# A change to a kernel

A Trainium2 kernel in raw Bass. Each change is traced through the code before it is run; then its result is given, and at the end why.

## The inputs

From the reference program:

~~~python
D_MODEL = 1024
BATCH = 1
SEQ = 512
DEPTH = 1
MEM_LEN = 256
MIX_W = 512
N_BRANCH = 3
CONV_K = 3
SB_HEADS = 8
SB_HEAD_DIM = MIX_W // SB_HEADS
SB_BLOCK = 128
RWKV_HEADS = 8
RWKV_HEAD = MIX_W // RWKV_HEADS
DECAY_LORA = 64
ICLR_LORA = 64
GATE_LORA = 128
VRES_LORA = 32
DECAY_SCALE = math.exp(-0.5)
CA_HEADS = 4
CA_HEAD_DIM = D_MODEL // CA_HEADS
FFN_DIM = 2816
FFN_CONV_K = 3
RMS_EPS = 1e-6
GN_EPS = 64e-5
CONV_COLS = 3 * MIX_W
SB_COLS = 3 * MIX_W
GATE_COLS = N_BRANCH * D_MODEL
RWKV_COLS = 3 * MIX_W + DECAY_LORA + ICLR_LORA + GATE_LORA
COMB_COLS = CONV_COLS + SB_COLS + GATE_COLS + RWKV_COLS
OFF_SB = CONV_COLS
OFF_GATE = OFF_SB + SB_COLS
OFF_RWKV = OFF_GATE + GATE_COLS
HEAD_DIM = 64
FOX_HEADS = 8
NSA_HEADS = 8
NSA_KV_GROUPS = 2
NSA_REP = NSA_HEADS // NSA_KV_GROUPS
CMP_BLOCK = 32
CMP_STRIDE = 16
CMP_HIDDEN = 256
SLC_BLOCK = 64
SLC_TOPK = 16
WINDOW = 512
Q_BLOCK = 128
REL_BUCKETS = 32
REL_MAX_DIST = 128
D_FF = 4 * D_MODEL
NEG_INF = -1e30
def setup_inputs(seed=0):
    out = dict(first_inputs(seed))
    for name, value in second_inputs(seed + 1).items():
        if name != "x":
            out[name + "_2"] = value
    return out
def setup_inputs(seed=0):
    import zlib
    import numpy as np
    out = dict(_drawn_inputs(seed))
    spreads = {}
    factors = {'k_k': 8.0,
     'lnx_w': 8.0,
     'lnx_b': 8.0,
     'gate_b': 8.0,
     'norm_ca': 8.0,
     'norm_mem': 8.0,
     'norm_ffn': 4.832,
     'ffn_conv_b': 4.404,
     'g_attn_2': 3.433,
     'cmp_pe_k_2': 6.316}
    for name, (base, spread) in spreads.items():
        noise = np.random.default_rng([zlib.crc32(name.encode()), seed]).standard_normal(out[name].shape)
        drawn = base * np.exp(spread * noise) if base else spread * noise
        out[name] = jnp.asarray(drawn.astype(out[name].dtype))
    for name, factor in factors.items():
        out[name] = (out[name] * factor).astype(out[name].dtype)
    return out
~~~

## The kernel

This version passes the check below. Parts that the changes do not touch are left out, as marked.

~~~python
import math
from contextlib import ExitStack
import numpy as np
import concourse.bass as bass
from concourse import mybir
P = 128
T = 512
NT = T // P
D = 1024
KD = D // P
MEM = 256
W = 512
NW = W // P
F = 2816
NF = F // P
HD = 64
HEADS = 8
# ... lines 18 to 20 left out
XN_HI, XN_LO = 55, 63
MIX_SCALE = 72
SECOND_SCALE = 72
NC_CMP = (T - 32) // 16 + 1
# ... lines 25 to 34 left out
PHASES = {
# ... lines 36 to 56 left out
VEC_AT = {}
# ... lines 58 to 73 left out
class Core:
# ... lines 75 to 85 left out
        self.arena = sb("arena", [P, TILES, T])
        self.parts = [nc.alloc_sbuf_tensor_at(f"arena_parts_{i}", [P, min(8, TILES - i), T], F32R, offset=base + i * T * 4)
                      for i in range(0, TILES, 8)]
# ... lines 89 to 100 left out
        self.cols = [blocks * P for n, blocks in PHASES.values() for _ in range(n)]
    def c(self, name, lo=0, n=None):
        at = CONST_AT[name] + lo
        return self.const[:, at:at + (n if n else dict(CONSTS)[name] - lo)]
    def v(self, name, i):
        return self.vec[:, VEC_AT[name] + i:VEC_AT[name] + i + 1]
    def sem(self, name):
        self.stage_sems.append(self.nc.alloc_semaphore(name))
        return self.stage_sems[-1]
    def pool_dma_sem(self, name):
        return self.nc.alloc_semaphore(name)
    def part(self, tile, lo=0, hi=T):
        return self.parts[tile // 8][:, tile % 8, lo:hi]
    def pair(self, hi, lo, tile):
        return self.part(hi + tile), self.part(lo + tile)
    def load_weights(self, sp, phase, lo, hi):
        src, cols, g0 = self.dram["w_" + phase], PHASES[phase][1] * P, self.loaded
# ... lines 118 to 144 left out
    def split_hi(self, act, g):
# ... lines 146 to 150 left out
        cols = self.cols[g]
        act.activation(self.w_hi[:, g % 2, 0:cols], self.raw[:, g % 2, 0:cols], ACT.Copy).then_inc(self.hi_ready, 1)
    def split_lo(self, dve, g):
# ... lines 154 to 156 left out
        cols = self.cols[g]
# ... lines 158 to 167 left out
    def weights(self, g, lo, hi):
        return self.w_hi[:, g % 2, lo:hi], self.w_lo[:, g % 2, lo:hi]
def product(pe, out, left, right, start, stop):
    pe.matmul(out, left[0], right[0], start=start, stop=False)
    pe.matmul(out, left[0], right[1], start=False, stop=False)
    return pe.matmul(out, left[1], right[0], start=False, stop=stop)
# ... lines 174 to 183 left out
def pe_gemm(core, pe, n, kc, rhs, ps, width=T, lowered=None):
# ... lines 185 to 206 left out
class Split:
    def __init__(self, core, name, src, parts, gain=None):
        self.core, self.src, self.parts, self.gain = core, src, parts, gain
        self.upper, self.lowered = core.sem(name + "_upper"), core.sem(name + "_lowered")
    def hi(self, act, k):
        scale = 1.0 if self.gain is None else self.gain(k)
        act.activation(self.parts(k)[0], self.src(k), ACT.Copy, scale=scale).then_inc(self.upper, 1)
    def lo(self, dve, k):
        hi, lo = self.parts(k)
        dve.wait_ge(self.upper, k + 1)
        if self.gain is None:
            dve.tensor_tensor(lo, self.src(k), hi.bitcast(F32), ALU.subtract).then_inc(self.lowered, 1)
        else:
            dve.scalar_tensor_tensor(lo, self.src(k), self.gain(k), hi.bitcast(F32), ALU.mult, ALU.subtract).then_inc(self.lowered, 1)
class TokenScale:
    def __init__(self, core, name, squares, bank, to, diagonal, column, width=T):
        self.core, self.squares, self.bank, self.to = core, squares, bank, to
# ... lines 224 to 236 left out
    def mean(self, dve):
        dve.wait_ge(self.summed, 1)
        dve.tensor_scalar(self.inverse, self.bank[:, 0:self.tiles], 1.0 / D, RMS_EPS, ALU.mult, ALU.add).then_inc(self.mean_ready, 1)
# ... lines 240 to 247 left out
    def place(self, dve, inverse):
        dve.tensor_tensor(self.diagonal.rearrange("p (n t) -> p n t", t=P),
                          self.core.c("ident").unsqueeze(1).broadcast_to([P, self.tiles, P]),
                          inverse.unsqueeze(2).broadcast_to([P, self.tiles, P]), ALU.mult).then_inc(self.diagonal_ready, 1)
    def spread_out(self, pe):
        pe.wait_ge(self.diagonal_ready, 1)
        pe.matmul(self.bank[:, 0:self.width], self.core.c("ones"), self.diagonal, start=True, stop=True).then_inc(self.spread, 1)
    def keep(self, act):
        act.wait_ge(self.spread, 1)
        act.activation(self.to, self.bank[:, 0:self.width], ACT.Copy).then_inc(self.ready, 1)
def h_split(core, name, gain, parts=None):
    return Split(core, name, lambda k: core.h[:, k, :], parts or (lambda k: core.pair(XN_HI, XN_LO, k)), lambda k: core.v(gain, k))
def pe_by_token(core, pe, groups, width, rhs, tiles, bank):
    per = core.cols[core.used] // width
    for q in range(groups):
        core.wait_weights(pe, core.used)
        for b in range(per):
            k = q * per + b
            x = rhs(k)
            for i in range(tiles):
                for lo in range(0, width, T):
                    n = min(T, width - lo)
                    mm = product(pe, bank(i, lo // T)[:, 0:n], (x[0][:, i * P:(i + 1) * P], x[1][:, i * P:(i + 1) * P]),
                                 core.weights(core.used, b * width + lo, b * width + lo + n), k == 0, k == groups * per - 1)
        mm.then_inc(core.groups_done, 1)
        core.used += 1
def setup_stage(core):
    nc, dram = core.nc, core.dram
    parts = 4
    per = KD // parts
    vec_in = core.sem("vec_in")
    const_in, wa_in, g_in = core.sem("const_in"), core.sem("wa_lora_in"), core.sem("g_lora_in")
    x_in = [core.sem(f"x_in{n}") for n in range(parts)]
# ... lines 281 to 283 left out
    with nc.Block() as block:
        @block.sync
        def _(sp):
            for n in range(2):
                sp.dma_start(core.h[:, n * per:(n + 1) * per, :], dram["x_t"][:, n * per:(n + 1) * per, :]).then_inc(x_in[n], 16)
            core.load_weights(sp, "proj", 0, 2)
            for n in range(2, parts):
                sp.dma_start(core.h[:, n * per:(n + 1) * per, :], dram["x_t"][:, n * per:(n + 1) * per, :]).then_inc(x_in[n], 16)
            sp.dma_start(core.const[:], dram["const"]).then_inc(const_in, 16)
            core.load_weights(sp, "proj", 2, RING)
            core.preloaded["proj"] = RING
        @block.scalar
        def _(act):
# ... lines 297 to 300 left out
            for n in range(parts):
                act.wait_ge(x_in[n], 16)
                for k in range(n * per, (n + 1) * per):
                    split.hi(act, k)
# ... lines 305 to 311 left out
        def _(dve):
# ... lines 313 to 318 left out
            for n in range(parts):
# ... lines 320 to 326 left out
def proj_stage(core):
# ... lines 328 to 331 left out
    value = core.arena[:, 34:38, :]
# ... lines 333 to 336 left out
    with ExitStack() as ctx:
        ps = ctx.enter_context(nc.psum_tensor("proj_ps", [P, 4, T], F32))
        ps_v = ctx.enter_context(nc.psum_tensor("proj_ps_v", [P, NT, T], F32))
        scale = TokenScale(core, "mix_in", [core.arena[:, 40 + n, :] for n in range(2)], ps_v[:, 0, :], scale_at,
                           core.arena[:, 71, :], 56)
        with nc.Block() as block:
            @block.sync
            def _(sp):
                core.stream(sp, "proj")
            @block.tensor
            def _(pe):
                x = lambda k: core.pair(XN_HI, XN_LO, k)
                scale.sums(pe)
                pe_gemm(core, pe, 2, KD, x, ps)
                scale.spread_out(pe)
                pe_gemm(core, pe, 12, KD, x, ps)
                pe_gemm(core, pe, 12, KD, x, ps)
                pe_gemm(core, pe, 8, KD, x, ps)
                pe.wait_ge(scale.ready, 1)
                pe_by_token(core, pe, 4, T, x, NT, lambda i, half: ps_v[:, i, :])
            @block.scalar
            def _(act):
                scale.root(act)
                for n in range(38):
                    core.split_hi(act, g0 + n + 2)
                    if n == 0:
                        scale.keep(act)
                act.wait_ge(core.groups_done, g0 + 38)
                for i in range(NT):
                    act.activation(value[:, i, :], ps_v[:, i, :], ACT.Copy, scale=scale.inverse[:, i:i + 1])
            @block.vector
            def _(dve):
                count = [0]
                def chained(ins):
                    ins.then_inc(steps, 1)
# ... lines 372 to 374 left out
                def take(n):
                    bank = ps[:, (e0 + n) % 4, :]
                    to = rwkv[:, n, :] if n < 14 else conv[:, n - 14, :] if n < 26 else qk[:, n - 26, :]
                    dve.wait_ge(core.groups_done, g0 + n + 1)
                    if 26 <= n < 30:
                        dve.scalar_tensor_tensor(to, bank, HD ** -0.5, scale_at, ALU.mult, ALU.mult).then_inc(core.banks_free, 1)
                    else:
                        dve.tensor_tensor(to, bank, scale_at, ALU.mult).then_inc(core.banks_free, 1)
                def shift(j):
# ... lines 384 to 386 left out
                    chained(dve.tensor_tensor(d[:, 1:T], p[:, 0:T - 1], p[:, 1:T], ALU.subtract))
# ... lines 388 to 399 left out
                    chained(dve.scalar_tensor_tensor(y[:, 2:T], u[:, 0:T - 2], core.v("conv_w", j), y[:, 2:T],
                                                     ALU.mult, ALU.add))
                    settled()
                    chained(dve.tensor_tensor(core.arena[:, j, :], y, b, ALU.mult))
                scale.mean(dve)
                scale.invert(dve)
                for n in range(38):
                    core.split_lo(dve, g0 + n + 2)
                    if n == 0:
                        dve.wait_ge(scale.ready, 1)
                    if n < 34:
                        take(n)
                    if 1 <= n < 15:
                        shift(n - 1)
                    if n >= 17 and (n - 17) % 3 == 0 and (n - 17) // 3 < NW:
                        convolve((n - 17) // 3)
def stick_breaking_stage(core):
# ... lines 417 to 530 stand in the diff
        @block.sync
        def _(sp):
            for sem in core.stage_sems:
                sp.sem_clear(sem)
    for sem in core.stage_sems:
        core.nc.release_semaphore(sem)
    core.stage_sems = []
def head_spread(core):
    return core.arena[0:HEADS, 70, :]
def time_mix_stage(core):
    nc, a = core.nc, core.arena
    r, k, v = a[:, 12:16, :], a[:, 16:20, :], a[:, 20:24, :]
    wa, xg, lora, g_lora = a[:, 24, :], a[:, 25, :], a[:, 53, :], a[:, 54, :]
    kk, bonus, key = a[:, 26:30, :], a[:, 30:34, :], a[:, 34:38, :]
    decay, rate, gate, sums = a[:, 38:42, :], a[:, 42:46, :], a[:, 46:50, :], a[:, 50:54, :]
    restart = a[:, 58, :]
    norm, rk = a[0:HEADS, 61, :], a[:, 65:69, :]
# ... lines 548 to 562 left out
    with ExitStack() as ctx:
        ps = ctx.enter_context(nc.psum_tensor("tm_ps", [P, 8, T], F32))
        with nc.Block() as block:
            @block.sync
            def _(sp):
                sp.dma_start(spread, core.dram["head_spread"]).then_inc(spread_in, 16)
                sp.wait_ge(spread_in, 16)
            @block.gpsimd
            def _(pool):
                pool.memset(restart, 1.0).then_inc(ready, 1)
                pool.wait_ge(ready, 1)
                pool.memset(restart[:, 0:T:P], 0.0).then_inc(ready, 1)
            @block.scalar
            def _(act):
                act.activation(wa[0:HD, :], wa[0:HD, :], ACT.Tanh).then_inc(inner, 1)
                act.activation(xg, xg, ACT.Sigmoid).then_inc(inner, 1)
                for c in range(NW):
                    act.wait_ge(lora_out, c + 1)
                    act.activation(decay[:, c, :], ps[:, 4 * (c % 2), :], ACT.Sigmoid, bias=core.v("w0", c))
                    act.activation(rate[:, c, :], ps[:, 4 * (c % 2) + 1, :], ACT.Sigmoid, bias=core.v("a0", c))
                    act.activation(gate[:, c, :], ps[:, 4 * (c % 2) + 2, :], ACT.Copy).then_inc(lora_taken, 1)
                act.wait_ge(norm_taken, 1)
                act.activation(norm, norm, ACT.Sqrt).then_inc(rooted, 1)
            @block.tensor
            def _(pe):
                pe.wait_ge(inner, 2)
                for c in range(NW):
                    if c >= 2:
                        pe.wait_ge(lora_taken, c - 1)
                    cols = slice(c * P, (c + 1) * P)
                    pe.matmul(ps[:, 4 * (c % 2), :], lora[0:HD, cols], wa[0:HD, :], start=True, stop=True)
                    pe.matmul(ps[:, 4 * (c % 2) + 1, :], lora[HD:P, cols], wa[HD:P, :], start=True, stop=True)
                    pe.matmul(ps[:, 4 * (c % 2) + 2, :], g_lora[:, cols], xg, start=True, stop=True).then_inc(lora_out, 1)
# ... lines 596 to 609 left out
            def _(dve):
# ... lines 611 to 621 left out
                for c in range(NW):
                    dve.wait_ge(lora_taken, c + 1)
                    dve.tensor_scalar(key[:, c, :], rate[:, c, :], -1.0, core.v("k_a", c), ALU.add, ALU.mult).then_inc(steps, 1)
                    n += 1
                    dve.wait_ge(steps, n)
                    dve.scalar_tensor_tensor(key[:, c, :], key[:, c, :], 1.0, k[:, c, :], ALU.add, ALU.mult).then_inc(steps, 1)
                    n += 1
                    dve.wait_ge(steps, n)
                    dve.tensor_tensor(rk[:, c, :], rk[:, c, :], key[:, c, :], ALU.mult).then_inc(bonus_in, 1)
# ... lines 631 to 641 left out
                for c in range(NW):
                    s3 = sums[:, c, :].rearrange("p (n t) -> p n t", t=P)
                    dve.tensor_tensor(s3, s3, mid[:, 4 * c:4 * c + 4].unsqueeze(2).broadcast_to([P, NT, P]), ALU.subtract)\
# ... lines 645 to 647 left out
                for c in range(NW):
                    dve.tensor_tensor(decay[:, c, :], sums[:, c, :], decay[:, c, :], ALU.subtract).then_inc(steps, 1)
# ... lines 650 to 656 left out
def time_mix_scale_stage(core):
    nc, a = core.nc, core.arena
    r, k_out, v, v_tok = a[:, 12:16, :], a[:, 16:20, :], a[:, 20:24, :], a[:, 12:16, :]
    kk, key, kk_tok, key_tok = a[:, 26:30, :], a[:, 34:38, :], a[:, 34:38, :], a[:, 26:30, :]
    before, rate, sums, upto = a[:, 38:42, :], a[:, 42:46, :], a[:, 50:54, :], a[:, 54:58, :]
# ... lines 662 to 669 left out
    turned = core.sem("ts_turned")
    placed = core.sem("ts_placed")
    chunks = lambda x: x.rearrange("p (n t) -> p n t", t=P)
    with ExitStack() as ctx:
        ps = ctx.enter_context(nc.psum_tensor("ts_ps", [P, 8, T], F32))
        with nc.Block() as block:
            @block.scalar
            def _(act):
                for c in range(NW):
                    act.activation(upto[:, c, :], sums[:, c, :], ACT.Exp, scale=-DECAY).then_inc(upto_ready, 1)
                    act.activation(before[:, c, :], before[:, c, :], ACT.Exp, scale=-DECAY).then_inc(before_ready, 1)
                    act.wait_ge(upto_ready, c + 1)
                    act.activation(sums[:, c, :], sums[:, c, :], ACT.Exp, scale=DECAY).then_inc(away_ready, 1)
                act.activation(core.small[:, 16:32], core.small[:, 0:16], ACT.Exp, scale=-DECAY)
                for n in range(12):
                    act.wait_ge(turned, n + 1)
# ... lines 686 to 690 left out
                    act.activation(out[:, n % 4, :], ps[:, n % 8, :], ACT.Copy).then_inc(placed, 1)
            @block.vector
            def _(dve):
# ... lines 694 to 696 left out
                for c in range(NW):
# ... lines 698 to 700 left out
                    dve.tensor_tensor(k_out[:, c, :], key[:, c, :], sums[:, c, :], ALU.mult).then_inc(k_made, 1)
# ... lines 702 to 707 left out
            def _(pe):
                for n in range(12):
# ... lines 710 to 714 left out
                    if n >= 8:
                        pe.wait_ge(placed, n - 7)
                    for c in range(NW):
                        mm = pe.transpose(ps[:, n % 8, c * P:(c + 1) * P], src[:, c, (n % 4) * P:(n % 4 + 1) * P], core.c("ident"))
                    mm.then_inc(turned, 1)
def time_mix_chunks_stage(core):
# ... lines 721 to 725 left out
    inv, turned = a[:, 69, :], a[:, 70:72, :]
# ... lines 727 to 730 left out
    LEVELS, HALF = 6, 4 * HD
# ... lines 732 to 746 left out
    blocks = lambda x: x.rearrange("p (m t) -> p m t", t=HD)
# ... lines 748 to 763 left out
    with ExitStack() as ctx:
        ps = ctx.enter_context(nc.psum_tensor("tc_ps", [P, 8, T], F32))
        with nc.Block() as block:
            @block.tensor
            def _(pe):
                both = [(c, side, 2 * c + side) for c in range(NW) for side in range(2)]
                def gram_unit(ch, kind, c):
# ... lines 771 to 773 left out
                    bank = unit_bank(ch, at)
# ... lines 775 to 778 left out
                    left = (b_out, k_out)[kind]
                    for side in range(2):
                        rows = block_rows(side)
# ... lines 782 to 784 left out
                def inverse_start(ch):
                    for half in range(2):
# ... lines 787 to 789 left out
                        for m in range(4):
                            for b in range(2):
                                rows = block_rows(b)
# ... lines 793 to 795 left out
                def products(ch, n):
                    g = LEVELS * ch + n
                    for half in range(2):
                        pe.wait_ge(level_ready, 2 * g + half + 1)
                        pe.wait_ge(step_ready, 2 * (g - 1) + half + 1)
                        if n >= 2:
                            for m in range(4):
                                for b in range(2):
                                    rows = block_rows(b)
                                    pe.matmul(ps[rows, INVERSE + half, block_cols(m)], inv[rows, block_cols(4 * half + m)],
                                              core.c("ident", b * HD, HD)[rows, :], start=True, stop=True)
                        for m in range(4):
                            for b in range(2):
                                rows = block_rows(b)
# ... lines 810 to 812 left out
                def step(ch, n):
                    for half in range(2):
                        pe.wait_ge(prod_ready, 2 * ((LEVELS - 1) * ch + n - 1) + half + 1)
                        for m in range(4):
                            for b in range(2):
                                rows = block_rows(b)
                                inv_t, prod = turned[rows, half, block_cols(m)], turned[rows, half, block_cols(4 + m)]
                                left, right = (inv_t, prod) if n < LEVELS - 1 else (prod, inv_t)
# ... lines 821 to 825 left out
                def right_side(ch):
# ... lines 827 to 843 left out
                    for c, side, h in both:
                        pe.matmul(o_ps(c, side), v_tok[:, ch, head_cols(h)], gram(ch, h)[:, 384:512], start=(ch == 0 and c == 0), stop=False,
                                  skip_group_check=True)
# ... lines 847 to 869 left out
                def finish(ch):
# ... lines 871 to 873 left out
                    if ch < NT - 1:
                        for c, side, h in both:
                            pe.matmul(s_ps(c, side), key_tok[:, ch, head_cols(h)], v_tok[:, ch, head_cols(h)], start=(c == 0), stop=False,
                                      skip_group_check=True)
                        for c, side, h in both:
                            pe.matmul(s_ps(c, side), b_tok[:, ch, head_cols(h)], sa[:, head_cols(h)], start=False, stop=True,
                                      skip_group_check=True)
                    for c, side, h in both:
                        mm = pe.matmul(o_ps(c, side), sa[:, head_cols(h)], gram(ch, h)[:, 128:256], start=False, stop=True,
                                       skip_group_check=True)
# ... lines 884 to 918 left out
            def _(pool):
                for ch in range(NT):
                    for n in range(LEVELS):
                        g = LEVELS * ch + n
                        for half in range(2):
# ... lines 924 to 927 left out
                            for b in range(2):
                                rows = block_rows(b)
                                ins = pool.tensor_tensor(blocks(level[g % 2])[rows, 4 * half:4 * half + 4, :],
# ... lines 931 to 1024 left out
                dve.tensor_tensor(unit, core.c("ident", 0, HD), core.c("ident", HD, HD), ALU.add).then_inc(unit_ready, 1)
# ... lines 1026 to 1059 left out
        ps = ctx.enter_context(nc.psum_tensor("to_ps", [P, 8, T], F32))
        with nc.Block() as block:
            @block.sync
            def _(sp):
                sp.dma_start(spread, core.dram["head_spread"]).then_inc(spread_in, 16)
                sp.wait_ge(spread_in, 16)
            @block.tensor
            def _(pe):
                for c in range(NW):
                    pe.matmul(ps[:, c, :], core.c("head_ones"), out[:, c, :], start=True, stop=True).then_inc(mean_done, 1)
                for c in range(NW):
                    pe.wait_ge(squared, c + 1)
                    mm = pe.matmul(ps[0:HEADS, 4, :], core.c("head_cols", c * HEADS, HEADS), square[:, c, :], start=(c == 0), stop=(c == NW - 1))
                mm.then_inc(var_done, 1)
                pe.wait_ge(spread_in, 16)
                pe.wait_ge(inverted, 1)
                for c in range(NW):
                    pe.matmul(ps[:, c, :], spread[:, c * P:(c + 1) * P], rstd, start=True, stop=True).then_inc(rstd_spread, 1)
            @block.scalar
            def _(act):
                for c in range(NW):
                    act.wait_ge(centred, c + 1)
                    act.activation(square[:, c, :], out[:, c, :], ACT.Square).then_inc(squared, 1)
                act.wait_ge(var_ready, 1)
                act.activation(rstd, rstd, ACT.Sqrt).then_inc(rooted, 1)
# ... lines 1085 to 1109 left out
def pe_gemm_deep(core, pe, n, per_tile, blocks, rhs, ps, lowered=None):
# ... lines 1111 to 1126 left out
    part = a[:, 3:5, :]
# ... lines 1128 to 1138 left out
        ps = ctx.enter_context(nc.psum_tensor("gt_ps", [P, 6, T], F32))
        with nc.Block() as block:
            @block.sync
            def _(sp):
                core.stream(sp, "gates")
# ... lines 1144 to 1229 left out
    def __init__(self, core, name, phase, rhs, ps, per_tile=1, squares=None, beside=None, source=None, gained=None, following=None,
                 lowered=None):
        self.core, self.phase, self.rhs, self.ps = core, phase, rhs, ps
# ... lines 1233 to 1263 left out
        core, squares, gained = self.core, self.squares, self.gained
# ... lines 1265 to 1288 left out
        core, squares, gained = self.core, self.squares, self.gained
# ... lines 1290 to 1323 left out
        ps = ctx.enter_context(nc.psum_tensor("mix_ps", [P, 4, T], F32))
# ... lines 1325 to 1327 left out
            def _(sp):
                mix.sync(sp)
            @block.gpsimd
            def _(pool):
                memory_load.gpsimd(pool)
            @block.tensor
            def _(pe):
                mix.tensor(pe)
            @block.scalar
            def _(act):
                mix.scalar(act)
            @block.vector
            def _(dve):
                mix.vector(dve)
class LoadMemory:
    def __init__(self, core):
        self.core, self.mem_in = core, core.pool_dma_sem("mem_in")
# ... lines 1345 to 1352 left out
def cross_projections_stage(core):
# ... lines 1354 to 1363 left out
    with ExitStack() as ctx:
        ps = ctx.enter_context(nc.psum_tensor("cp_ps", [P, 4, T], F32))
        ps_v = ctx.enter_context(nc.psum_tensor("cp_ps_v", [P, 4, T], F32))
# ... lines 1367 to 1371 left out
            def _(sp):
                core.load_weights(sp, "ca", RING, 24)
                core.load_weights(sp, "ca", 24, 24 + RING)
                core.preloaded["ca"] = 24 + RING
# ... lines 1376 to 1448 left out
    def __init__(self, scores, n, values, add=None, add_query=None, keep=None, gate=None, first=True, last=True, group=0):
        self.scores, self.n, self.values = scores, n, values
        self.add, self.add_query, self.keep, self.gate = add, add_query, keep, gate
# ... lines 1452 to 1459 left out
    exp_ready = core.sem(name + "_exp_ready")
    inverse = core.sem(name + "_inverse")
    prob_ready = core.sem(name + "_prob_ready")
    turned = core.sem(name + "_turned")
    turned_ready = core.sem(name + "_turned_ready")
    out_done = core.sem(name + "_out_done")
# ... lines 1466 to 1470 left out
        ps = ctx.enter_context(nc.psum_tensor(name + "_ps", [P, 8, T], F32))
# ... lines 1472 to 1474 left out
                def scores(u):
                    x = units[u]
                    if u >= 4:
                        pe.wait_ge(exp_ready, u - 3)
                    for n, (lhs, rhs) in enumerate(x.scores):
                        mm = pe.matmul(ps[:, u % 4, 0:x.n], lhs, rhs, start=(n == 0), stop=(n == len(x.scores) - 1))
                    mm.then_inc(scores_done, 1)
                def turn(u):
                    x = units[u]
                    pe.wait_ge(prob_ready, u + 1)
                    if u >= 2:
                        pe.wait_ge(turned_ready, u - 1)
                    for lo in range(0, x.n, P):
                        n = min(P, x.n - lo)
                        mm = pe.transpose(ps[0:n, 4 + u % 2, lo:lo + P], score_sb[:, u % 4, lo:lo + n], core.c("ident"))
                    mm.then_inc(turned, 1)
# ... lines 1491 to 1520 left out
                def place(u):
                    x = units[u]
                    act.wait_ge(turned, u + 1)
                    if u >= 2:
                        act.wait_ge(out_done, u - 1)
                    rows = min(P, x.n)
                    width = (x.n + P - 1) // P * P
                    act.activation(turned_sb[0:rows, u % 2, 0:width], ps[0:rows, 4 + u % 2, 0:width], ACT.Copy)\
                       .then_inc(turned_ready, 1)
# ... lines 1530 to 1608 left out
        self.core, self.ps, self.split = core, ps, split
        self.taps, self.hidden, self.plain, self.scale_at = a[:, 44:48, :], a[:, 48:50, :], a[:, 53:55, :], a[:, 71, :]
        self.scale = TokenScale(core, "fu_in", [a[:, 50 + n, :] for n in range(2)], scale_bank, self.scale_at, a[:, 72, :], 56)
        self.now, self.steps, self.tapped = core.sem("fu_now"), core.sem("fu_steps"), core.sem("fu_tapped")
        self.gated, self.made = core.sem("fu_gated"), core.sem("fu_made")
# ... lines 1614 to 1618 left out
        core, x = self.core, lambda k: self.core.pair(XN_HI, XN_LO, k)
        pe_gemm(core, pe, 1, KD, x, self.ps, lowered=self.split.lowered)
# ... lines 1621 to 1626 left out
        core, which = self.core, lambda n: n // 2 + NF * (n % 2)
        def part(j):
            act.wait_ge(self.made, j + 1)
            act.activation(core.pair(0, NF, j)[0], self.hidden[:, j % 2, :], ACT.Copy).then_inc(self.upper, 1)
# ... lines 1631 to 1647 left out
        core, which = self.core, lambda n: n // 2 + NF * (n % 2)
# ... lines 1649 to 1686 left out
        a, sem = core.arena, core.sem
        self.core, self.ps = core, ps
# ... lines 1689 to 1707 left out
        ps = self.ps
# ... lines 1709 to 1732 left out
        core, ps = self.core, self.ps
# ... lines 1734 to 1746 left out
def middle_region(core):
# ... lines 1748 to 1767 left out
    with ExitStack() as ctx:
        ps = ctx.enter_context(nc.psum_tensor("sp_ps", [P, 4, T], F32))
        ps_v = ctx.enter_context(nc.psum_tensor("sp_ps_v", [P, 4, T], F32))
# ... lines 1771 to 1774 left out
        bias = RelativeBias(core, ps_v)
# ... lines 1776 to 1782 left out
            def _(sp):
                cawo.sync(sp)
                up.sync(sp)
                down.sync(sp)
                core.stream(sp, "in2")
# ... lines 1788 to 1920 left out
    soft = a[:, 34, 288:320].rearrange("p (i n) -> p i n", i=NT)
    rows = [a[HD * n:HD * n + HEADS, 11, :] for n in range(2)]
    sums = core.small[:, 0:32].rearrange("p (i n) -> p i n", i=NT)
    shifted, logged, steps = core.sem("fg_shifted"), core.sem("fg_logged"), core.sem("fg_steps")
    soft_ready, summed = core.sem("fg_soft_ready"), core.sem("fg_summed")
    with ExitStack() as ctx:
        ps = ctx.enter_context(nc.psum_tensor("fg_ps", [P, 2, T], F32))
        with nc.Block() as block:
            @block.vector
            def _(dve):
                bias = core.vec[:, VEC_AT["b_forget"]:VEC_AT["b_forget"] + 8].unsqueeze(1).broadcast_to([P, NT, 8])
                dve.tensor_tensor(x, logits[:, :, 0:8], bias, ALU.add).then_inc(shifted, 1)
                dve.wait_ge(shifted, 1)
                dve.wait_ge(logged, 3)
                dve.tensor_scalar(x, x, -1.0, 0.0, ALU.mult, ALU.max).then_inc(steps, 1)
                dve.wait_ge(steps, 1)
                dve.tensor_tensor(soft, soft, x, ALU.add).then_inc(soft_ready, 1)
                dve.wait_ge(summed, 1)
                dve.tensor_scalar(sums, ps[:, 0, 0:32].rearrange("p (i n) -> p i n", i=NT), -1.0, None, ALU.mult)
# ... lines 1940 to 1969 left out
def compress_stage(core):
    nc, a, dram = core.nc, core.arena, core.dram
    B = NC_CMP
    blocks = a[:, 35:39, :].rearrange("p a t -> p (a t)")[:, 0:2 * 16 * (2 * B + 1)].rearrange("p (s l n) -> p s l n", s=2, l=16)
# ... lines 1974 to 1977 left out
    bias = a[:, 43, 8 * B:8 * B + 4].rearrange("p (s f) -> p s f", s=2)
    keys, values = a[:, 54, 0:B], a[0:B, 54, 128:256]
    last_in = core.sem("cm_last_in")
    moved, placed, copied_k = core.sem("cm_moved"), core.sem("cm_placed"), core.sem("cm_copied_k")
    copied, pos_ready = core.sem("cm_copied"), core.sem("cm_pos_ready")
    hidden_done, hidden_ready, out_done = core.sem("cm_hidden_done"), core.sem("cm_hidden_ready"), core.sem("cm_out_done")
    with ExitStack() as ctx:
        ps = ctx.enter_context(nc.psum_tensor("cm_ps", [P, 8, T], F32))
        with nc.Block() as block:
            @block.sync
            def _(sp):
                sp.wait_ge(hidden_done, 1)
                sp.dma_start(pieces[3], dram["cmp_w1_v"][:, :, P:2 * P]).then_inc(last_in, 16)
            @block.gpsimd
            def _(pool):
                for g in range(2):
                    ins = pool.tensor_copy(of_group(slice(0, HD), 1, g), by_block(a[HD * g:HD * g + HD, 25, 0:T - 1]))
                ins.then_inc(copied, 1)
# ... lines 1996 to 2038 left out
            def _(act):
                for n in range(4):
                    act.wait_ge(moved, n + 1)
                    act.activation(of_group(slice(HD, P), n // 2, n % 2), by_block(ps[HD:P, 4 * (n // 2) + 2 + n % 2, 0:T - 1]), ACT.Copy)\
                       .then_inc(placed, 1)
                for n in range(4):
                    act.wait_ge(pos_ready, n + 1)
                    act.activation(hidden[:, n // 2, n % 2, :], ps[:, 4 * (n // 2) + 2 + n % 2, 0:2 * B], ACT.Silu,
                                   bias=bias[:, n // 2, n % 2:n % 2 + 1]).then_inc(hidden_ready, 1)
class LogitsTwo:
    def __init__(self, core, ps, pairs):
        self.core, self.ps = core, ps
# ... lines 2051 to 2055 left out
    def tile(self, g):
        return self.core.arena[:, 4 + g, :]
# ... lines 2058 to 2061 left out
        core = self.core
        for _ in range(self.per_pair):
# ... lines 2064 to 2090 left out
    def __init__(self, n, scores, values, cols, group, first=True, last=True, query=None, add=None, keep=None, gate=None):
        self.n, self.scores, self.values, self.cols, self.group = n, scores, values, cols, group
        self.first, self.last, self.query, self.add, self.keep, self.gate = first, last, query, add, keep, gate
def fox_pairs(core):
    a = core.arena
    query, key, value, mask = a[:, 12:16, :], a[:, 16:20, :], a[:, 28:32, :], a[:, 8, :]
# ... lines 2097 to 2111 left out
    query, keys = a[:, 20:24, :], (None, a[:, 26, :], a[:, 27, :])
# ... lines 2113 to 2143 left out
    exp_ready = core.sem("pa_exp_ready")
    inverse = core.sem("pa_inverse")
    prob_ready = core.sem("pa_prob_ready")
    turned = core.sem("pa_turned")
    turned_ready = core.sem("pa_turned_ready")
    out_done = core.sem("pa_out_done")
# ... lines 2150 to 2152 left out
        ps = ctx.enter_context(nc.psum_tensor("pa_ps", [P, 7, T], F32))
        logits = LogitsTwo(core, ctx.enter_context(nc.psum_tensor("pa_ps_logits", [P, T], F32))[:], count)
        bank = lambda p: ps[:, 2 * (p % 2):2 * (p % 2) + 2, :]
        with nc.Block() as block:
            @block.sync
            def _(sp):
                core.stream(sp, "logits2")
            @block.gpsimd
            def _(pool):
                logits.scale(pool)
            @block.tensor
            def _(pe):
                def scores(p):
                    x = pairs[p]
                    if p >= 2:
                        pe.wait_ge(biased, p - 1)
                    steps = len(x.scores[0])
                    for m in range(steps):
                        for side in range(2):
                            mm = pe.matmul(bank(p)[:, side, 0:x.n], *x.scores[side][m], start=(m == 0), stop=(m == steps - 1))
                    mm.then_inc(scores_done, 1)
                def turn(p):
                    x = pairs[p]
                    pe.wait_ge(prob_ready, p + 1)
                    if p:
                        pe.wait_ge(turned_ready, p)
                    for side in range(2):
                        for lo in range(0, x.n, P):
                            n = min(P, x.n - lo)
                            mm = pe.transpose(ps[0:n, 4 + side, lo:lo + P], score_sb[p % 3][:, side, lo:lo + n], core.c("ident"))
                    mm.then_inc(turned, 1)
# ... lines 2184 to 2215 left out
                def place(p):
                    x = pairs[p]
                    act.wait_ge(turned, p + 1)
                    if p >= 2:
                        act.wait_ge(out_done, p - 1)
                    rows, width = min(P, x.n), (x.n + P - 1) // P * P
                    act.activation(turned_sb[p % 2][0:rows, :, 0:width], ps[0:rows, 4:6, 0:width], ACT.Copy).then_inc(turned_ready, 1)
# ... lines 2223 to 2283 left out
        self.core, self.ps = core, ps
        self.part, self.total = a[:, 46, :], a[:, 47:49, :]
        self.g0, _ = core.plan(PHASES["branch2"][0], 0)
# ... lines 2287 to 2297 left out
        core = self.core
# ... lines 2299 to 2310 left out
        core, total = self.core, self.total
# ... lines 2312 to 2322 left out
        core, total = self.core, self.total
# ... lines 2324 to 2423 left out
            def _(sp):
                branches.sync(sp)
                out2.sync(sp)
                f1a.sync(sp)
                f2a.sync(sp)
                f1b.sync(sp)
                f2b.sync(sp)
                for k in range(KD):
                    sp.wait_ge(finished, k + 1)
                    sp.dma_start(core.dram["out"][:, k, :], result(k)).then_inc(out_stored, 16)
                sp.wait_ge(out_stored, 16 * KD)
            @block.tensor
            def _(pe):
                branches.tensor(pe)
                out2.tensor(pe)
                f1a.tensor(pe)
                f2a.tensor(pe)
                f1b.tensor(pe)
                f2b.tensor(pe)
                f2b.squares_final(pe)
                last.sums(pe)
                last.spread_out(pe)
            @block.scalar
            def _(act):
                branches.scalar(act)
                out2.scalar(act)
                f1a.scalar(act)
                f2a.scalar(act)
                f1b.scalar(act)
                f2b.scalar(act)
                last.root(act)
# ... lines 2455 to 2595 left out
def kernel(**inputs):
# ... lines 2597 to 2600 left out
    dram = {n: nc.dram_tensor(n, a.shape, mybir.dt.from_np(a.dtype), kind="ExternalInput").ap() for n, a in arrays.items()}
    dram["out"] = nc.dram_tensor("out", (P, KD, T), F32, kind="ExternalOutput").ap()
# ... lines 2603 to 2605 left out
~~~

## The check

Each version is built for the chip and then run in the instruction-level simulator with its race detector on. The run must end, and the outputs must be finite and agree with the reference within bounds. A version can fail by a data race, a semaphore race, a deadlock, NaN or inf, wrong values, a read of memory that it has not written, or a refusal by the build. The simulator fills memory that was never written with NaN and refuses most reads of bytes that still belong to an earlier tile.

## Change 1, to the kernel above

~~~diff
--- before.py
+++ after.py
@@ -417,114 +417,145 @@
     nc = core.nc
     query, key = core.arena[:, 26:30, :], core.arena[:, 30:34, :]
     value = core.arena[:, 34:38, :]
-    flat = core.arena[:, 38:53, :].rearrange("p a t -> p (a t)")
-    log_buf = [flat[:, b * 1280:(b + 1) * 1280] for b in range(2)]
-    soft = [flat[:, 2560 + b * 1280:2560 + (b + 1) * 1280] for b in range(2)]
-    att = [flat[:, 5120 + b * 1280:5120 + (b + 1) * 1280] for b in range(2)]
-    start = [0, 512, 896, 1152]
+    flat = lambda tile: core.arena[:, tile:tile + 5, :].rearrange("p a t -> p (a t)")
+    pair_of = lambda tile: [flat(tile)[:, b * 1280:(b + 1) * 1280] for b in range(2)]
+    keep, stop, att = pair_of(38), pair_of(43), pair_of(63)
+    begin = [core.arena[:, 48, :], core.arena[:, 48, P:], core.arena[:, 49, 0:384]]
+    below = core.arena[:, 50, 0:P]
+    att_t = [core.arena[:, 55 + 4 * b:59 + 4 * b, :].rearrange("p j (i t) -> p j i t", t=P) for b in range(2)]
+    PARTS = [(0, 512), (512, 384), (896, 384)]
+    BLOCKS = [(3, 0, 0), (2, 1, 0), (1, 2, 0), (0, 2, 256)]
+    made = core.sem("sb_made")
+    below_ready = core.sem("sb_below_ready")
     scores_ready = core.sem("sb_scores_ready")
-    abs_ready = core.sem("sb_abs_ready")
-    exp_ready = core.sem("sb_exp_ready")
-    log_ready = core.sem("sb_log_ready")
-    soft_part = core.sem("sb_soft_part")
-    soft_ready = core.sem("sb_soft_ready")
-    weight_ready = core.sem("sb_weight_ready")
+    keep_ready = core.sem("sb_keep_ready")
+    stop_ready = core.sem("sb_stop_ready")
+    masked = core.sem("sb_masked")
+    left = core.sem("sb_left")
     att_ready = core.sem("sb_att_ready")
+    turned = core.sem("sb_turned")
+    placed, placed_last = core.sem("sb_placed"), core.sem("sb_placed_last")
     out_done = core.sem("sb_out_done")
     out_taken = core.sem("sb_out_taken")
     with ExitStack() as ctx:
         ps = ctx.enter_context(nc.psum_tensor("sb_ps", [P, 6, T], F32))
         ps_out = ctx.enter_context(nc.psum_tensor("sb_ps_out", [P, 2, T], F32))
-        def tile(h, j):
-            bank, lo = (j, 0) if j < 3 else (2, 256)
-            return ps[:, 3 * (h % 2) + bank, lo:lo + T - j * P]
-        def parts(h, buf):
-            return [(ps[:, 3 * (h % 2) + m, 0:n], buf[h % 2][:, lo:lo + n]) for m, lo, n in ((0, 0, 512), (1, 512, 384), (2, 896, 384))]
+        bank = lambda h, m: ps[:, 3 * (h % 2) + m, :]
+        part = lambda buf, h, m: buf[h % 2][:, PARTS[m][0]:PARTS[m][0] + PARTS[m][1]]
         with nc.Block() as block:
             @block.tensor
             def _(pe):
                 def scores(h):
-                    c, off = h // 2, HD * (h % 2)
-                    if h >= 2:
-                        pe.wait_ge(att_ready, h - 1)
-                    for j in range(NT):
-                        mm = pe.matmul(tile(h, j), key[off:off + HD, c, j * P:(j + 1) * P], query[off:off + HD, c, j * P:T],
-                                       start=(j < 3), stop=False, skip_group_check=True)
-                    mm.then_inc(scores_ready, 1)
-                def weights(h):
-                    pe.wait_ge(soft_ready, h + 1)
-                    for j in range(NT):
-                        pe.matmul(tile(h, j)[:, 0:P], core.c("ident"), core.c("neg_diag_t"), start=False, stop=False,
-                                  skip_group_check=True)
-                        for m in range(j, NT):
-                            mm = pe.matmul(tile(h, j)[:, (m - j) * P:T - j * P], core.c("neg_tri" if m == j else "neg_ones"),
-                                           soft[h % 2][:, start[m]:start[m] + T - m * P], start=False, stop=(m == NT - 1),
-                                           skip_group_check=True)
-                    mm.then_inc(weight_ready, 1)
-                def output(h):
-                    c, off = h // 2, HD * (h % 2)
-                    pe.wait_ge(att_ready, h + 1)
+                    c, rows = h // 2, slice(HD * (h % 2), HD * (h % 2) + HD)
+                    for i, m, lo in BLOCKS:
+                        if h >= 2 and i and m < 2:
+                            pe.wait_ge(placed, 2 * (h - 2) + m + 1)
+                        elif h >= 2 and i:
+                            pe.wait_ge(placed_last, h - 1)
+                        mm = pe.matmul(bank(h, m)[:, lo:lo + (i + 1) * P], query[rows, c, i * P:(i + 1) * P], key[rows, c, 0:(i + 1) * P],
+                                       start=True, stop=True)
+                        if i != 1:
+                            mm.then_inc(scores_ready, 1)
+                def turn(h):
+                    for i, m, lo in BLOCKS:
+                        if i:
+                            pe.wait_ge(att_ready, 3 * h + m + 1)
+                        for j in range(i + 1):
+                            cols = slice(lo + j * P, lo + (j + 1) * P)
+                            mm = pe.transpose(bank(h, m)[:, cols], part(att, h, m)[:, cols], core.c("ident"))
+                        if i != 1:
+                            mm.then_inc(turned, 1)
+                def output(c):
+                    pe.wait_ge(placed, 4 * c + 4)
+                    pe.wait_ge(placed_last, 2 * c + 2)
                     if c >= 2:
                         pe.wait_ge(out_taken, c - 1)
                     for j in range(NT):
-                        mm = pe.matmul(ps_out[off:off + HD, c % 2, j * P:T], value[:, j, h * HD:(h + 1) * HD],
-                                       att[h % 2][:, start[j]:start[j] + T - j * P], start=(j == 0), stop=(j == NT - 1),
-                                       skip_group_check=True)
+                        for side in range(2):
+                            h = 2 * c + side
+                            mm = pe.matmul(ps_out[HD * side:HD * side + HD, c % 2, j * P:T], value[:, j, h * HD:(h + 1) * HD],
+                                           att_t[side][:, j, j:NT, :].rearrange("p i t -> p (i t)"), start=(j == 0), stop=(j == NT - 1),
+                                           skip_group_check=True)
                     mm.then_inc(out_done, 1)
                 scores(0)
+                scores(1)
+                pe.wait_ge(made, 4)
                 for h in range(HEADS):
-                    if h + 1 < HEADS:
-                        scores(h + 1)
-                    weights(h)
-                    if h >= 1:
-                        output(h - 1)
-                output(HEADS - 1)
+                    turn(h)
+                    if h >= 2 and h % 2 == 0:
+                        output(h // 2 - 1)
+                    if h + 2 < HEADS:
+                        scores(h + 2)
+                output(NW - 1)
+            @block.gpsimd
+            def _(pool):
+                pool.memset(begin[0], 0.0).then_inc(made, 1)
+                pool.memset(begin[2], 0.0).then_inc(made, 1)
+                pool.wait_ge(made, 2)
+                pool.tensor_copy(begin[0][:, T - P:], core.c("ident"))
+                pool.tensor_copy(begin[2][:, P:384].rearrange("p (n t) -> p n t", t=P),
+                                 core.c("ident").unsqueeze(1).broadcast_to([P, 2, P])).then_inc(made, 1)
+                pool.memset(flat(63), 0.0).then_inc(made, 1)
+                pool.wait_ge(below_ready, 1)
+                for h in range(HEADS):
+                    for m, (_, n) in enumerate(PARTS):
+                        blocks = 1 if m < 2 else 2
+                        pool.wait_ge(keep_ready, 3 * h + m + 1)
+                        diag = part(keep, h, m)[:, n - blocks * P:].rearrange("p (n t) -> p n t", t=P)
+                        pool.tensor_tensor(diag, diag, below.unsqueeze(1).broadcast_to([P, blocks, P]), ALU.mult).then_inc(masked, 1)
             @block.scalar
             def _(act):
-                def logs(h):
-                    act.wait_ge(scores_ready, h + 1)
-                    if h >= 2:
-                        act.wait_ge(soft_part, h - 1)
-                    for banks, cols in parts(h, log_buf):
-                        ins = act.activation(cols, banks, ACT.Abs)
-                    ins.then_inc(abs_ready, 1)
-                    act.wait_ge(abs_ready, h + 1)
-                    act.activation(log_buf[h % 2], log_buf[h % 2], ACT.Exp, scale=-1.0).then_inc(exp_ready, 1)
-                    act.wait_ge(exp_ready, h + 1)
-                    act.activation(log_buf[h % 2], log_buf[h % 2], ACT.Ln, bias=1.0).then_inc(log_ready, 1)
-                def weights(h):
-                    act.wait_ge(weight_ready, h + 1)
-                    if h >= 2:
-                        act.wait_ge(out_done, h - 1)
-                    for i, (banks, cols) in enumerate(parts(h, att)):
-                        ins = act.activation(cols, banks, ACT.Exp)
-                    ins.then_inc(att_ready, 1)
-                logs(0)
+                def breaks(h, m):
+                    act.wait_ge(scores_ready, 3 * h + m + 1)
+                    n = PARTS[m][1]
+                    act.activation(part(keep, h, m), bank(h, m)[:, 0:n], ACT.Sigmoid, scale=-1.0).then_inc(keep_ready, 1)
+                    act.activation(part(stop, h, m), bank(h, m)[:, 0:n], ACT.Sigmoid).then_inc(stop_ready, 1)
+                def place(h, m):
+                    if h < 0:
+                        return
+                    i = 3 - m
+                    act.wait_ge(turned, 3 * h + m + 1)
+                    act.activation(att_t[h % 2][:, 0:i + 1, i, :], bank(h, m)[:, 0:(i + 1) * P].rearrange("p (j t) -> p j t", t=P),
+                                   ACT.Copy).then_inc(placed, 1)
                 for h in range(HEADS):
-                    if h + 1 < HEADS:
-                        logs(h + 1)
-                    weights(h)
+                    breaks(h, 0)
+                    place(h - 1, 0)
+                    breaks(h, 1)
+                    place(h - 1, 1)
+                    breaks(h, 2)
+                place(HEADS - 1, 0)
+                place(HEADS - 1, 1)
             @block.vector
             def _(dve):
-                def softplus(h):
-                    dve.wait_ge(log_ready, h + 1)
-                    if h >= 2:
-                        dve.wait_ge(weight_ready, h - 1)
-                    for (banks, cols), (_, logs) in zip(parts(h, soft), parts(h, log_buf)):
-                        ins = dve.scalar_tensor_tensor(cols, banks, 0.0, logs, ALU.max, ALU.add)
-                    ins.then_inc(soft_part, 1)
-                    dve.wait_ge(soft_part, h + 1)
-                    for j in range(NT):
-                        diag = soft[h % 2][:, start[j]:start[j] + P]
-                        ins = dve.tensor_tensor(diag, diag, core.c("causal4", 0, P), ALU.mult)
-                    ins.then_inc(soft_ready, 1)
+                def weights(h, m):
+                    n = PARTS[m][1]
+                    run = part(keep, h, m)
+                    dve.wait_ge(masked, 3 * h + m + 1)
+                    dve.tensor_tensor_scan(run[:, ::-1], run[:, ::-1], begin[m][:, ::-1], 0.0, ALU.mult, ALU.add).then_inc(left, 1)
+                    dve.wait_ge(stop_ready, 3 * h + m + 1)
+                    dve.wait_ge(left, 3 * h + m + 1)
+                    for lo, hi in ((0, n),) if m < 2 else ((0, 256), (256, n)):
+                        ins = dve.tensor_tensor(part(att, h, m)[:, lo:hi - 1], part(stop, h, m)[:, lo:hi - 1], run[:, lo + 1:hi], ALU.mult)
+                    ins.then_inc(att_ready, 1)
+                def place_last(h):
+                    if h < 0:
+                        return
+                    dve.wait_ge(turned, 3 * h + 3)
+                    dve.tensor_copy(att_t[h % 2][:, 0:2, 1, :], bank(h, 2)[:, 0:2 * P].rearrange("p (j t) -> p j t", t=P))
+                    dve.tensor_copy(att_t[h % 2][:, 0, 0, :], bank(h, 2)[:, 2 * P:3 * P]).then_inc(placed_last, 1)
                 def take(c):
-                    dve.wait_ge(out_done, 2 * c + 2)
+                    dve.wait_ge(out_done, c + 1)
                     dve.tensor_copy(core.arena[:, 4 + c, :], ps_out[:, c % 2, :]).then_inc(out_taken, 1)
+                dve.scalar_tensor_tensor(below, core.c("neg_tri"), -1.0, core.c("ident"), ALU.mult, ALU.subtract).then_inc(below_ready, 1)
+                dve.wait_ge(made, 4)
                 for h in range(HEADS):
-                    softplus(h)
-                    if h >= 2 and h % 2 == 0:
+                    weights(h, 0)
+                    place_last(h - 1)
+                    weights(h, 1)
+                    weights(h, 2)
+                    if h >= 3 and h % 2:
                         take(h // 2 - 1)
+                place_last(HEADS - 1)
                 take(NW - 1)
 def clear_semaphores_stage(core):
     with core.nc.Block() as block:
~~~

### Trace

1. The diff, in order.
 - Buffers: `log_buf`/`soft`/`att` become `keep` (tiles 38-42), `stop` (43-47) and `att` (63-67). New are `begin` (48, 49), `below` (50) and `att_t` (55-58 for b=0, 59-62 for b=1).
 - Semaphores: `made`, `below_ready`, `keep_ready`, `stop_ready`, `masked`, `left`, `turned`, `placed` and `placed_last` come in. The log, soft and weight ones go.
 - PE: scores have queries on partitions; `turn` transposes back into the same banks; `output(c)` handles two heads.
 - Pool: fills `begin`, zeroes `att`, masks diagonals.
 - ACT: two sigmoids per part, and `place` for m=0,1.
 - DVE: scan, product, `place_last`, `take`.

2. Do the new tiles collide? `flat(tile)` spans 5*512 = 2560 columns, exactly two buffers of 1280. The ranges 38-42, 43-47, 48, 49, 50, 55-62 and 63-67 are disjoint. They miss 26-37 (query, key, value) and 53, 54, where `time_mix_stage` has its `lora` and `g_lora`. Tiles 55-67 lie over the `XN_HI`/`XN_LO` pairs that proj read. `time_mix_stage` also uses 58, 61 and 65:69 as scratch. The stage order and the caller lie in omitted lines, so no fault can be drawn from that.

3. Is the arithmetic right? The old `neg_tri`, used as a stationary operand, summed soft over later keys, so it should be -1 at column <= row. Then `below` is 1 for key < query strictly. The scan runs from the right with state = keep*state + begin. It gives 0 beyond the diagonal, 1 at it, and products of keep to the left. The product `stop[k]*run[k+1]` matches the stick-breaking weight. For m=2, block 0 (256..383) is scanned first. At column 255 the masked keep is 0, so the state resets. Columns 255 and 383 of `att` are left to the memset, and PE waits `made` 4 before turning. Values are consistent if every buffer is intact.

4. Initialisation on Pool: `made` reaches 2 after the two memsets. The copies into `begin` follow `pool.wait_ge(made, 2)`. The first copy carries no increment, but each core finishes its share of it before the next instruction, whose completion needs all eight cores, so `made` 3 and 4 cover it. DVE waits for 4, and `begin[1]` lies within `begin[0]`. Pool touches SBUF only. Closed.

5. Score banks, h=0: `scores_ready` rises at i=3, 2, 0, giving 1, 2, 3; `breaks(0, m)` waits m+1. For bank 2, i=1 and i=0 both use start=True, but each is a single matmul on its own columns, and clearing bits loses no data. For h=2: i=3 waits `placed` 1, i=2 waits 2, and i=1 waits `placed_last` 1. These are respectively `place(0,0)`, `place(0,1)` and `place_last(0)`, the readers of those banks. Last, h=7: waits 11, 12 and 6, matching head 5. Reuse of the banks is ordered.

6. Does a transpose overwrite a bank that ACT still reads? `turn(h)` waits `att_ready` 3h+m+1. DVE had waited `stop_ready` 3h+m+1, which comes after both sigmoids of that part. The i=0 transposes follow i=1's wait. Ordered.

7. `keep`, `stop` and `att` reuse: `breaks(2,0)` needs `scores_ready` 7, which follows `placed` 1, then `turned` 1, then `att_ready` 1, so head 0's part has been consumed. DVE's `weights(2,0)` writing `att[0]` is behind `stop_ready` 7 and so behind the transposes of head 0. The same-engine read after the scan has its `left` wait, which the Trainium skill's vector page requires.

8. Who protects `att_t`? Buffer b serves every head with h%2 = b. Head 0 and head 2 both use tiles 55-58. Writers: ACT's `place(h, m)` with only `act.wait_ge(self…)`-style guard, here `act.wait_ge(turned, 3 * h + m + 1)`, and DVE's `place_last` with `dve.wait_ge(turned, 3 * h + 3)`. Reader: `output(c)` through `att_t[side]`. The removed ACT code had `act.wait_ge(out_done, h - 1)` before rewriting its weights; that wait went, and none replaced it. Now `out_done` is waited only in `take`. The quotation with `self…` is wrong: the code has only the `turned` line in `place`.

9. Could `turned` supply the order? PE's program by hand: scores(0), scores(1); h=0: turn(0), scores(2); h=1: turn(1), scores(3); h=2: turn(2), output(0), scores(4). So `turned` reaches 7, 8 and 9 in turn(2), all before output(0) is issued. ACT in its iteration h=3 runs `breaks(3, 0)`, which needs `scores_ready` 10 from scores(3), issued in PE's iteration 1. Then `place(2, 0)` waits `turned` 7 and writes `att_t[0][:, 0:4, 3, :]`, while output(0), still ahead on PE, is to read `att_t[0]` for head 0, with `[:, j, j:NT, :]` covering i=3 for every j.

10. Is another edge present? `breaks(3,0)` hangs on `placed` 3 only. `att_ready` 7 comes from `weights(2, 0)`, with no `out_done` behind it. DVE's first `out_done` wait is `take(0)`, at the end of its iteration 3, after `place_last(2)`. That writes `att_t[0][:, 0:2, 1, :]` after `turned` 9, also before any guarantee of output(0). Nothing orders either writer after the reader. Depending on timing, output(0) may read head 2's weights for head 0. The same recurs for head 4 against output(1) and head 6 against output(2).

11. Odd heads: `place(3, 0)` waits `turned` 10 from turn(3), issued after output(0). The tensor page states that matmuls finish in program order, so side 1 is covered. Only the even side is open.

12. Deadlock: turn(2) needs `att_ready` 9, from `breaks(2, ·)`, fed by scores(2). That waits for head 0's placements, which ACT and DVE make in their iteration 1. output(0) needs `placed` 4 and `placed_last` 2, made in ACT and DVE iteration 2; DVE's follows `weights(2,0)`, which does not need output(0). `take(0)` needs `out_done` 1, and output(2) needs `out_taken` 1. No cycle appears.

13. PSUM in `output`: the two sides occupy partitions 0-63 and 64-127, so their interleaved groups are in different quadrants. `out_taken` guards c>=2, and j=0 covers all columns. Sound.

14. Weighing: no build refusal, hang or unwritten read was found. The unordered overwrite of `att_t[0]` exists on every schedule, since no semaphore chain joins output(0) to `place(2, 0)`. Wrong values would be its consequence, met later than the detector's report. The forecast is a data race in SBUF between ACT (and DVE) writes and PE reads of tiles 55-58.

Verdict before the run: it fails with a data race (chance of passing: 4 in 100).

### Result

The version failed with a data race.

~~~text
RaceCondition: Single-core race (core 0)
WRITE(arena) without proper synchronization with prior op READ(arena) which is PE instruction #968, but this WRITE is only synchronized with PE instructions through #961.
Prior Instruction I-1215 :  PE Matmult wait:S[sb_placed_last]>=2 out=[dt.float32@sb_ps_out_set:[[1024, 64], [1, 512]]] in=[dt.float32@arena_set+28160:[[37376, 128], [1, 512]], dt.float32@arena_set+17408:[[37376, 128], [1, 64]]] start_tensor_calc=True stop_tensor_calc=False tile_size=(128, 64) tile_position=(0, 0) 
Current Instruction I-1446 : ACT Activation wait:S[sb_turned]>=7 out=[dt.float32@arena_set+28544:[[37376, 128], [512, 4], [1, 128]]] in=[dt.float32@sb_ps_set:[[3072, 128], [1, 512]], 0, 1, 0] func=ActivationFunctionType.Copy  update:S[sb_placed]++1
  F
~~~

## Trying a fix

Steps 8 to 10 found it. The message's write is ACT's `place(2, 0)`, held only by `sb_turned` 7, which covers PE through #961; the read is PE #968 in `output(0)`. Issuing `output` before `turn(h)` makes `turned` cover that read, for `place_last` too.

~~~diff
--- before.py
+++ after.py
@@ -482,7 +482,7 @@
                 pe.wait_ge(made, 4)
                 for h in range(HEADS):
-                    turn(h)
                     if h >= 2 and h % 2 == 0:
                         output(h // 2 - 1)
+                    turn(h)
                     if h + 2 < HEADS:
                         scores(h + 2)
~~~

`turned` 7 to 9 now follow `output(0)` on PE, so both writers of `att_t[0]` wait for its reads; heads 4 and 6 follow suit. The risk is deadlock, but `scores(3)` already needs `placed` 4 and `placed_last` 2, which is all `output(0)` needs. For `output(2)`, `take(0)` needs only `out_done` 1 and DVE work through head 3. What remains is a value error behind the race. Chance of passing: 88 in 100.

The patched version passed the check.

The run confirms that the reported race is gone, with no deadlock or value error behind it; the patched version was not run on a chip. It cures the fault: only PE's issue order changed, and `turned` now covers the reads of `att_t[0]`. Given up is issuing an even head's `turn` ahead of the previous pair's `output`. `out_done` waits in both `place` and `place_last` were another place to mend.

## Why change 1 failed

Between barriers, only a semaphore orders one engine's write after another's read. The rule comes from the code and the Trainium skill's page on the architecture, which calls the engines independent. Before the change, `act.wait_ge(out_done, h - 1)` kept ACT from rewriting its weights early.

A chip could be harmed too: likely head 2's weights in head 0's output, since PE still waits for `att_ready` 8 and 9 while ACT may write (not run).

The trace in hindsight. Steps 8 to 10 decided it: the dropped `out_done` wait, then the raise in `turn(2)`. They reach exactly the reported pair.

Step 8 is false in "`act.wait_ge(self…)`-style guard": no such line stands in the diff, as its own last sentence admits. Step 10 is false in "`breaks(3,0)` hangs on `placed` 3 only": `scores(3)` also stands behind `turn(1)` (`att_ready` 4 to 6) and `scores(2)` (`placed` 1 and 2, `placed_last` 1). None of these follows `output(0)`, so the conclusion holds.

Step 2 leaves the stage order open, and step 3 rests on a reading of `neg_tri`, whose values are not printed. The patched version's pass shows that neither hid a fault that this check finds. The DVE write by `place_last(2)` that step 10 adds is unnamed in the message; the patch orders it too.

To carry over. When a change drops a consumer-done wait on a reused buffer, check that some wait still ahead of the next write counts an increment that cannot come before the last read of that slot has ended. The read's own increment serves, and so does one ordered after it, directly or through other waits.
